# A change to a kernel

A Trainium2 kernel in raw Bass. Each change is traced through the code before it is run; then its result is given, and at the end why.

## The inputs

From the reference program:

~~~python
D_MODEL = 2048
BATCH = 1
SEQ = 256
DEPTH = 1
MIX_WIDTH = D_MODEL
RWKV_WIDTH = MIX_WIDTH // 2
RWKV_HEAD = 64
RWKV_HEADS = RWKV_WIDTH // RWKV_HEAD
DECAY_LORA = 64
AAA_LORA = 64
GATE_LORA = 160
RWKV_LN_EPS = 64e-5
ATT_WIDTH = MIX_WIDTH - RWKV_WIDTH
ATT_HEAD = 128
ATT_HEADS = ATT_WIDTH // ATT_HEAD
ATT_KV_HEADS = 2
IDX_HEADS = 16
IDX_HEAD = 64
TOPK_MAX = 256
Q_BLOCK = 128
ROPE_THETA = 500000.0
N_MEM = 256
CROSS_HEADS = 4
CROSS_HEAD = 128
D_FF = 4 * D_MODEL
NORM_EPS = 1e-5
RWKV_SPLITS = (RWKV_WIDTH, RWKV_WIDTH, RWKV_WIDTH, DECAY_LORA, AAA_LORA, GATE_LORA)
ATT_SPLITS = (ATT_WIDTH, ATT_KV_HEADS * ATT_HEAD, ATT_KV_HEADS * ATT_HEAD,
              IDX_HEADS * IDX_HEAD, IDX_HEAD, IDX_HEADS)
RWKV_COLS = sum(RWKV_SPLITS)
ATT_COLS = sum(ATT_SPLITS)
IN_COLS = RWKV_COLS + ATT_COLS
GRID_W = 64
CTX_LEN = 256
N_MIXERS = 3
N_MOD = 6
EPS = 1e-6
NEG_INF = -1e30
D_FF_2 = 5632
FFN_CONV = 3
CHUNK = 128
A_WIDTH = 2 * D_MODEL
A_GROUPS = 16
NA_HEADS = 16
def setup_inputs(seed=0):
    out = dict(first_inputs(seed))
    for name, value in second_inputs(seed + 1).items():
        if name != "x":
            out[name + "_2"] = value
    return out
def setup_inputs(seed=0):
    import zlib
    import numpy as np
    out = dict(_drawn_inputs(seed))
    spreads = {}
    factors = {'a0': 3.11,
     'k_k': 3.615,
     'lnx_w': 5.928,
     'lnx_b': 6.297,
     'norm_cross': 8.0,
     'norm_mem': 8.0,
     'norm_mlp': 7.546,
     'ffn_conv_b_2': 5.219}
    for name, (base, spread) in spreads.items():
        noise = np.random.default_rng([zlib.crc32(name.encode()), seed]).standard_normal(out[name].shape)
        drawn = base * np.exp(spread * noise) if base else spread * noise
        out[name] = jnp.asarray(drawn.astype(out[name].dtype))
    for name, factor in factors.items():
        out[name] = (out[name] * factor).astype(out[name].dtype)
    return out
~~~

## The kernel

This version passes the check below. Parts that the changes do not touch are left out, as marked.

~~~python
from contextlib import ExitStack
import numpy as np
import concourse.bass as bass
from concourse import mybir
F32 = mybir.dt.float32
F32R = mybir.dt.float32r
I32 = mybir.dt.int32
U8 = mybir.dt.uint8
ALU = mybir.AluOpType
ACT = mybir.ActivationFunctionType
AX_X = mybir.AxisListType.X
P = 128
T = 256
D = 2048
# ... lines 15 to 23 left out
EPS_1 = 1e-5
EPS_2 = 1e-6
# ... lines 26 to 29 left out
ADA_MLP = 128
ADA_UO = 64
ADA_V = 32
# ... lines 33 to 41 left out
NPAR = _n
# ... lines 43 to 50 left out
class Steps:
    def __init__(self, sems, names):
        self.sems, self.names, self.next = sems, names.split(), [0] * len(sems)
    def wait(self, eng, g, i, name):
        eng.wait_ge(self.sems[g], len(self.names) * i + self.names.index(name) + 1)
    def done(self, ins, g, name):
        assert self.names[self.next[g]] == name, (self.names[self.next[g]], name)
        self.next[g] = (self.next[g] + 1) % len(self.names)
        ins.then_inc(self.sems[g], 1)
def make_mixers(nc, at, sem, A, K, e):
# ... lines 61 to 81 left out
    def temps(name, shape, early, early_stride, late, late_stride):
        first, rest = lane(name + "_", shape, early, early_stride), lane(name, shape, late, late_stride)
# ... lines 84 to 166 left out
    def sync(sp):
        for g in lanes:
            sp.wait_ge(YD.sems[g], RWKV_ALL)
# ... lines 170 to 188 left out
    def early_swaps(sp, stream):
        stream(0, 16)
        sp.wait_ge(rt_zero, 3)
        sp.wait_ge(e["evac_done"], 8 + 4)
        for a in (0, CH):
            sp.dma_start(kd[a:a + CH, 0, :], proj[R_KI:R_KI + CH, T_KI, 1:TW]).then_inc(kd_in, 16)
            for to, fr in ((0, 8), (8, 0)):
                sp.dma_start(kd[a + to:a + to + 8, 1, :], proj[R_KI + fr:R_KI + fr + 8, T_KI, 1:TW]).then_inc(kd_in, 16)
        stream(16, 28)
        sp.wait_ge(e["evac_done"], 8 + 8)
        swap_rows(sp, "r0", T_QI)
        swap_rows(sp, "r1", T_QI + 2)
    def gpsimd(pool):
        k = [0]
        def link(ins):
            ins.then_inc(tab_p, 1)
            k[0] += 1
            pool.wait_ge(tab_p, k[0])
# ... lines 207 to 220 left out
        def swap_halves(name, tile, last):
            ID.wait(pool, 0, 0, last)
# ... lines 223 to 309 left out
    def scalar(act, split_first):
# ... lines 311 to 403 left out
        for g in lanes:
            act.wait_ge(YD.sems[g], RWKV_ALL)
# ... lines 406 to 454 left out
        def d(name, ins, chain=False):
# ... lines 456 to 523 left out
        def jd(name, ins, chain=False):
# ... lines 525 to 619 left out
    def pd(dve, i, g, name, ins, chain=False):
# ... lines 621 to 672 left out
    def vector(dve, split_first):
# ... lines 674 to 678 left out
        def cd(i, g, name, ins, chain=False):
# ... lines 680 to 687 left out
        def first(i):
# ... lines 689 to 726 left out
        def yd_(i, g, name, ins, chain=False):
# ... lines 728 to 760 left out
        def hd_(name, ins, chain=False):
# ... lines 762 to 895 left out
    def tensor(pe):
# ... lines 897 to 914 left out
        def first(i):
# ... lines 916 to 1114 left out
    return dict(sync=sync, early_swaps=early_swaps, gpsimd=gpsimd, scalar=scalar, vector=vector, tensor=tensor, loads=loads,
                late_loads=late_loads, lora_act=lora_act, index_scalar=index_scalar,
                index_vector=index_vector, index_tensor=index_tensor, lo=HD.sems[0], lo_all=len(HD.names))
# ... lines 1118 to 1174 left out
        self.n0, self.g0, self.lens, self.iters, self.S = n0, g0, lens, iters, sum(lens)
# ... lines 1176 to 1185 left out
def build(nc, A, out):
# ... lines 1187 to 1189 left out
    def sems(names):
        return [sem(x) for x in names.split()]
# ... lines 1192 to 1194 left out
    K = 1024
    def at(name, shape, off, dt=F32, end=None):
        size = 4
        for d in shape[1:]:
            size *= d
        assert off + size <= (room if end is None else end), (name, off, size)
        return nc.alloc_sbuf_tensor_at(name, shape, dt, offset=base + off)
    O_RAW, O_HI, O_LO, O_XN, O_ACT, O_P = 16 * K, 32 * K, 48 * K, 64 * K, 96 * K, 128 * K
    O_KV = O_P + (48 * TW * 4 + 31) // 32 * 32
    O_ADA = O_KV + 8 * K
    O_PAR = O_ADA + 8 * K
    O_TMP = O_PAR + (NPAR * 4 + 31) // 32 * 32
# ... lines 1207 to 1241 left out
    ssq = at("ssq", [P, 2, 8], O_TMP + 11 * K + 736)
    scr = at("scr", [P, 16], O_TMP + 11 * K + 800)
    nfg = at("nfg", [P, DC], O_TMP + 11 * K + 928)
    nt = at("nt", [P, 8, 2], O_TMP + 11 * K + 864)
# ... lines 1246 to 1248 left out
    fin = at("fin", [P, 2, D], O_P + 16 * K)
    hn = at("hn", [P, 2, 4, P], O_P)
    xs = at("xs", [P, DC, 2, P], O_P + 8 * K)
    nfrow = at("nfrow", [P, DC, P], O_P + 24 * K)
# ... lines 1253 to 1258 stand in the diff
        c = COL[name] + j
        return par[:, bass.ds(c, n)] if not isinstance(c, int) else par[:, c:c + n]
# ... lines 1261 to 1263 left out
    for name, it, lens in [("w_in", 6, [8, 8]), ("mix_out", 1, [8] * 4), ("k", 1, [8]), ("q", 1, [8]),
                           ("v", 1, [8]), ("o", 1, [2] * 4), ("mlp", 4, [8] * 8), ("a_v", 4, [8, 8]), ("a_uo", 2, [8] * 8),
                           ("ffn", 2, [8] * 12), ("ffn_tail", 1, [8] * 6 + [6] * 4)]:
        L[name] = Lin(n, g, lens, it)
        n += it * sum(lens)
# ... lines 1269 to 1271 left out
    AHEAD = {"mix_out": "k", "k": "q", "q": "v", "v": "o", "o": "mlp", "mlp": "a_v", "a_v": "a_uo", "a_uo": "ffn",
             "ffn": "ffn_tail"}
    FED = ("w_in", "mlp", "a_v", "ffn")
    primed = lambda nm: 2 * RING if nm in FED else RING if nm in AHEAD.values() else int(nm == "mix_out")
    LATE = ("v", "o", "mlp", "a_uo")
    THEN = {"o": "mlp", "mlp": "a_v", "a_uo": "ffn"}
# ... lines 1278 to 1281 left out
    hi_done, lo_done, slot_used, tile_done, hl_done, evac_done = sems(
        "hi_done lo_done slot_used tile_done hl_done evac_done")
    ada_sum, mod_done, c_in, c_done, r_kept = sems("ada_sum mod_done c_in c_done r_kept")
    par_in, const_in, mem_in, mix_in, out_in = sems("par_in const_in mem_in mix_in out_in")
    sq_done, ss_done, stat_done, rt_done, rs_done, rstd_done = sems(
        "sq_done ss_done stat_done rt_done rs_done rstd_done")
    rs2_done, spread_done, xp_done, xh_done, xn_ready = sems("rs2_done spread_done xp_done xh_done xn_ready")
# ... lines 1289 to 1295 stand in the diff
    y_done, y_sum, s_done, pads = sems("y_done y_sum s_done pads")
    NORM = {nm: k for k, nm in enumerate(["mix", "mem", "cross", "mlp", "final", "g0", "g1", "out"])}
    SQ, k = {}, 0
    for nm, c in [("mix", 16), ("mem", 16), ("cross", 16), ("mlp", 16)]:
        SQ[nm] = (k, k + c)
        k += c
    XP = {nm: 16 * k for k, nm in enumerate(["mix", "mem", "cross", "mlp", "g0", "g1"])}
# ... lines 1303 to 1315 stand in the diff
        if b == 0:
            eng.wait_ge(tile_done, 3 * lin.group(i, g) + 3)
        else:
            eng.wait_ge(slot_used, lin.slot(i, lin.ends[g]) + RING)
    stat_bank = {nm: L[ph].bank(0, 0) for nm, ph in [("mix", "w_in"), ("mlp", "mlp")]}
    stat_bank["mem"], stat_bank["cross"] = L["mix_out"].bank(0, 1), L["q"].bank(0, 0)
    SPREADS = ["mix", "mlp"]
# ... lines 1323 to 1329 stand in the diff
    loaded = []
    def preload(act, func):
# ... lines 1332 to 1336 left out
    mixer = make_mixers(nc, at, sem, A, K, dict(O_HI=O_HI, O_ACT=O_ACT, O_KV=O_KV, proj=proj, par=par,
                                                col=col, one=one, ps=ps, ident=ident, act_in=act_in,
                                                evac_done=evac_done, apart=apart, preload=preload, memx=memx, mem_in=mem_in, par_in=par_in,
                                                O_HL=O_TMP, O_RAW=O_RAW, O_ADA=O_ADA, xn_ready=xn_ready, sh_done=sh_done,
                                                p_done=8 + 4 * 12))
    norm_after = {"mlp": L["mlp"].g0}
    FT = {"ffn": 0, "ffn_tail": 64}
    FC = {"ffn": 0, "ffn_tail": 32}
# ... lines 1345 to 1356 left out
    def cross_exponentials(act):
        for k in range(4):
            XD.wait(act, 0, 0, f"ng{k}")
            for b in range(2):
                XA.done(act.activation(sx[:, k, b, :], score_of(k)[:, b, :], ACT.Exp, bias=stx[:, k, b:b + 1],
                                       scale=nt[:, 7, b:b + 1], accum_out=stx[:, k, 2 + b:3 + b]), 0, f"e{k}{b}")
# ... lines 1363 to 1365 left out
    def cross_high(act, k):
        XT.wait(act, 0, 0, f"o{k}")
        XA.done(act.activation(act_in[:, k, 0:T], ps[:, out_bank(k), 0:T], ACT.Copy), 0, f"h{k}")
# ... lines 1369 to 1391 left out
    def cross_low(dve, k):
        XA.wait(dve, 0, 0, f"h{k}")
        XD.done(dve.tensor_tensor(act_in[:, k, T:2 * T], ps[:, out_bank(k), 0:T], act_in[:, k, 0:T].bitcast(F32), ALU.subtract),
                0, f"lo{k}")
# ... lines 1396 to 1425 left out
    v_summed, v_root, v_scaled, w_scaled, mixed, shaped = sems("v_summed v_root v_scaled w_scaled mixed shaped")
# ... lines 1427 to 1430 left out
    def rstd_scalar(act):
        preload(act, ACT.Sqrt)
        act.wait_ge(v_summed, 2)
        act.activation(avs[:, 2, :], avs[:, 1, :], ACT.Sqrt, scale=-2.0).then_inc(v_root, 1)
        act.wait_ge(v_summed, 6)
        act.wait_ge(mix_in, 32)
        for k in range(4):
            w = slice(4 * k, 4 * k + 4)
            act.activation(wsr[0][:, w, :], wst[:, w, :], ACT.Copy, scale=avs[:, 3, 0:1]).then_inc(w_scaled, 1)
    def rstd_vector(dve):
        n = [0]
        def link(ins):
            ins.then_inc(v_summed, 1)
            n[0] += 1
            dve.wait_ge(v_summed, n[0])
        total, half_x, root, y, y2 = (avs[:, k, :] for k in range(5))
# ... lines 1447 to 1467 left out
    def mixing(pe, g, s):
# ... lines 1469 to 1475 left out
        pe.wait_ge(evac_done, 8 + 4 * (uo.g0 + g))
# ... lines 1477 to 1484 left out
    def _(sp):
        for q in range(4):
            sp.dma_start(h[:, 4 * q:4 * q + 4, :], A["xT"][:, 4 * q:4 * q + 4, :]).then_inc(x_in[q], 16)
        def load(n, r):
            sp.wait_ge(lo_done, n + 1)
            sp.dma_start(raw[:, r, :], A["stream"][bass.ds(n, 1), :, :].rearrange("a p c -> (a p) c"))\
              .then_inc(w_landed[r], 16)
        def load_ada(m, r):
            sp.wait_ge(ada_sum, m + 1)
# ... lines 1494 to 1499 left out
        first = L["mix_out"].n0
        mixer["early_swaps"](sp, stream)
        stream(28, first)
        mixer["sync"](sp)
        for r in range(RING):
            load(first + r, r)
        sp.wait_ge(mixer["lo"], mixer["lo_all"])
        def stream_with_ada(n0, m0, count):
            with sp.Fori(0, (count - 4) // 4) as q:
# ... lines 1509 to 1515 left out
        mlp, a_v, uo = L["mlp"], L["a_v"], L["a_uo"]
        stream(first + 4, mlp.n0 + 4)
        stream_with_ada(mlp.n0, 0, ADA_MLP)
        stream(a_v.n0, a_v.n0 + 4)
        stream_with_ada(a_v.n0, ADA_MLP, ADA_V)
        stream(uo.n0, uo.n0 + 68)
# ... lines 1522 to 1532 stand in the diff
        pool.memset(zero[:, :], 0.0).then_inc(cols_zero, 1)
        pool.memset(ones[:, :], 1.0).then_inc(cols_zero, 1)
        def sum_squares(nm):
            n0 = SQ[nm][0]
            if NORM[nm] > 0 and nm != "mem":
                pool.wait_ge(stat_done, 1 if nm == "cross" else NORM[nm])
            if nm == "mem":
                pool.wait_ge(stat_done, 1)
                pool.sem_inc(ss_done, 1)
            for m in range(n0, SQ[nm][1] - (0 if nm in ("mem", "cross") else 4)):
# ... lines 1543 to 1546 left out
                acc, new, first = (ssm, sqm[:, q % 4, :], q == 0) if nm == "mem" else (ss, tt[:, q % 4, :], q == 0)
                if first:
# ... lines 1549 to 1552 left out
        sum_squares("mem")
        sum_squares("cross")
        sum_squares("mlp")
    @block.scalar
    def _(act):
# ... lines 1558 to 1561 left out
        def split(lin):
            def f(i, p):
# ... lines 1564 to 1566 left out
                act.activation(whi[:, r, :], raw[:, r, :], ACT.Copy).then_inc(hi_done, 1)
            return f
        def half(lin, i, g, t, last=False):
            tile_wait(act, lin, i, g, 3 if last else t)
            act.wait_ge(evac_done, lin.tile(i, g, t) + 5)
            act.activation(hl[:, t, :], ps[:, lin.bank(g, t), T:2 * T], ACT.Copy).then_inc(hl_done, 2 if last else 1)
# ... lines 1573 to 1577 left out
        def norm(nm):
# ... lines 1579 to 1581 left out
            act.activation(y, x, ACT.Sqrt, scale=-2.0).then_inc(rs_done, n)
        def prepare(nm, shift=None, chunks=range(DC), ahead=None):
# ... lines 1584 to 1590 left out
        def scale_piece(nm, k):
            a, b = PIECES[k]
            act.activation(xs[:, a:b, 1, :], ht[:, a:b, 1, :], ACT.Copy, scale=nt[:, 5 if nm == "g0" else 4, 1:2]).then_inc(scaled_a, 1)
        def turned_high(nm, ahead):
            act.wait_ge(rstd_done, RS[nm])
            for j in range(DC):
# ... lines 1597 to 1601 left out
                act.activation(xn[:, j, 0:T], tt[:, j % 4, :], ACT.Copy).then_inc(xh_done, 1)
        def residual(nm, i, down):
            def f(g):
                def q(t):
                    j = 4 * (g - down) + t
                    act.wait_ge(h_sum, HS[nm][0] + 16 * i + j + 1)
# ... lines 1608 to 1610 left out
        def token_residual(nm, lin, i, g, b):
# ... lines 1612 to 1620 left out
            else:
                act.wait_ge(h_sum, HS[nm][0] + 8 * i + 2 * q + b + 1)
            act.activation(junk, ht[:, 4 * q:4 * q + 4, b, :], ACT.Square, accum_out=sst[:, 0, b, q:q + 1]).then_inc(sqt_done, 1)
            if nm == "mlp":
                act.wait_ge(hn_done, 2 * q + b + 1)
                junk = tt[:, 2 * b:2 * b + 2, :].rearrange("p a (c f) -> p (a c) f", f=P)
                act.activation(junk, hn[:, b, :, :], ACT.Square, accum_out=sst[:, 1, b, q:q + 1]).then_inc(sqt_done, 1)
        def gate_copies(lin, k):
            for t in range(4):
                act.wait_ge(gate_turned, 4 * k + t + 1)
                act.activation(gate_row[:, 4 * t:4 * t + 4, :], ps[:, lin.bank(1 - k, t), :].rearrange("p (a f) -> p a f", f=P), ACT.Copy)\
                   .then_inc(gate_done, 1)
# ... lines 1633 to 1636 left out
        def high(nm, i, m):
            act.wait_ge(r_done, AI[nm] + 16 * i + m + 1)
            act.activation(act_in[:, m, 0:T], tt[:, m % 4, :], ACT.Copy).then_inc(ah_done, 1)
        def run(nm, evac, aside=None, early=None):
            lin = L[nm]
            schedule(unrolled if nm in ("w_in", "a_v", "a_uo") else loop, lin.iters, lin.lens, split(lin), lambda i, g, t: evac(lin, i, g, t),
                     primed(nm), split(L[AHEAD[nm]]) if nm in AHEAD and nm not in LATE else None, aside, nm in TAIL_FIRST, early,
                     split(L[THEN[nm]]) if nm in THEN else None, 3 if nm == "o" else 2)
# ... lines 1645 to 1680 left out
        act.dma_start(one(cbc[:, :, :]), A["crow"].to_broadcast([P, D])).then_inc(c_in, 16)
# ... lines 1682 to 1691 left out
        def cross_norm(i, p):
            if p == CROSS_AT:
                norm("cross")
            if 5 <= p <= 8:
                act.wait_ge(slot_used, L["k"].n0 + RING)
                for j in range(4 * (p - 5), 4 * (p - 4)):
                    act.wait_ge(h_sum, HS["mix_out"][0] + j + 1)
# ... lines 1699 to 1707 left out
        run("q", half, early=tables)
        cross_exponentials(act)
        def values(lin, i, g, b):
# ... lines 1711 to 1716 left out
            act.activation(vx[:, :, b, :], ps[:, lin.bank(0, 2 * b), :].rearrange("p (a c) -> p a c", a=4), ACT.Copy)\
               .then_inc(evac_done, 2)
            act.sem_inc(hl_done, 2)
        def copies(i, p):
            if p in (5, 6):
                cross_copy(act, p - 5)
            if p == 8:
                split(L["o"])(0, 0)
                cross_copy(act, 2)
# ... lines 1726 to 1735 stand in the diff
            if p == 9:
                split(L["mlp"])(0, 3)
# ... lines 1738 to 1740 left out
            for j in range(j0, j0 + 4):
                act.wait_ge(evac_done, L["o"].tile(0, j // 4, j % 4) + 9)
                act.activation(xn[:, j, 0:T], h[:, j, :], ACT.Identity, bias=zero[:, :], scale=col("norm_mlp", j)).then_inc(xh_done, 1)
            squares(h, tt, SQ["mlp"][0], range(j0, j0 + 4))
        run("o", lambda lin, i, g, t: None, gained)
# ... lines 1746 to 1748 left out
        act.dma_start(nfrow[:, :, :].rearrange("p a f -> p (a f)"), A["nfrow"].to_broadcast([P, D])).then_inc(nf_in, 16)
# ... lines 1750 to 1754 left out
        def root(i, p):
            if isinstance(i, int) and (i, p) == (0, 8):
# ... lines 1757 to 1763 stand in the diff
                        act.activation(h[:, j:j + 2, :].rearrange("p a f -> p (a f)"), ps[:, L["mlp"].bank(k, t), :], ACT.Copy)\
                           .then_inc(conv_done, 1)
        run("mlp", mlp, turn_h, early=root)
        norm("final")
        turned_high("g0", split(L["a_v"]))
# ... lines 1769 to 1785 left out
        run("a_v", a_v)
# ... lines 1787 to 1804 left out
        def ffn(nm, up):
            def f(lin, i, g, t):
                if g >= up:
                    return token_residual(nm, lin, i, g, t)
                k4 = FT[nm] + 4 * (len(lin.lens) - 4) * i + 4 * g
                def middle(t):
                    act.wait_ge(evac_done, lin.tile(i, g, t) + 9)
                    apart(act)
                    a = FC[nm] + 16 * i + 2 * g + t % 2
                    c = COL["conv"] + 8 * a + 4 * (t // 2)
                    w = lambda q: par[:, c + q:c + q + 1] if isinstance(c, int) else par[:, bass.ds(c + q, 1)]
                    act.activation(yc[:, t, :], zc[:, t, 1:T + 1], ACT.Identity, bias=w(3), scale=w(1))\
                       .then_inc(y_done, 1)
                def gate(t):
                    if t < 2:
                        act.wait_ge(y_sum, 2 * (k4 + t) + 2)
                        act.activation(yc[:, t, :], yc[:, t, :], ACT.Silu).then_inc(s_done, 1)
                def hi(t):
                    if t >= 2:
                        high(nm, i, 2 * g + t - 2)
                staged(t, lambda t: half(lin, i, g, t), middle, gate, hi)
            return f
        def gate_beside(i, p):
            if (i, p) == (0, 17):
                gate_copies(L["ffn"], 1)
                act.wait_ge(ada_sum, 4 + 192)
                act.dma_start(fgrow[:, :, :].rearrange("p a f -> p (a f)"), A["fgrow"].to_broadcast([P, D])).then_inc(fg_in, 16)
        run("ffn", ffn("ffn", 8), gate_beside)
        def root_beside(i, p):
            if p == 57:
                preload(act, ACT.Sqrt)
        run("ffn_tail", ffn("ffn_tail", 6), root_beside)
# ... lines 1837 to 1845 stand in the diff
        dve.sem_inc(evac_done, 8)
        dve.sem_inc(ada_sum, 4)
# ... lines 1848 to 1857 left out
        def sum_ada(n):
            q, half, r = n // 2, n % 2, n % 4
            dve.wait_ge(ada_landed[r], 16 * (n // 4) + 16)
            if half:
                dve.wait_ge(ada_sum, n + 4)
            dve.tensor_tensor_reduce(ada_land[r], ada_land[r], cbc[:, half, :], 1.0,
                                     mod[:, q:q + 1] if half else col("ada_b", q), ALU.mult, ALU.add, mod[:, q:q + 1])\
               .then_inc(ada_sum, 1)
        def sum_two_slots_on(n0):
            def f(i, p):
                if p % 2 and p < 67 and (p, n0 + 32 * i) not in ((65, 96), (65, ADA_MLP + 32)):
                    if p == 5:
                        sum_ada(n0 + 32 * i)
                    sum_ada(n0 + 32 * i + (p - 3) // 2)
            return f
        def add(lin, i, g, t, dst, count=1):
            dve.wait_ge(hl_done, lin.tile(i, g, t) + 1)
            dve.tensor_tensor(dst, ps[:, lin.bank(g, t), 0:T], hl[:, t, :], ALU.add).then_inc(evac_done, count)
        def norm(nm, eps, eps_then=None):
            n = 1 if eps_then is None else 2
# ... lines 1878 to 1883 stand in the diff
            if nm in norm_after:
                dve.wait_ge(evac_done, 8 + 4 * norm_after[nm])
            wide = nm == "mem"
            half_x, root, y, sq = ((nx[:, 0, :], nx[:, 1, :], rstd[:, :], nx[:, 1, :]) if wide else
                                   (nt[:, k:k + n, :] for k in range(0, 8, 2)))
            def link(ins):
                ins.then_inc(rstd_done, 1)
# ... lines 1891 to 1908 stand in the diff
            link(dve.tensor_tensor(sq, y, y, ALU.mult))
            link(dve.tensor_tensor(sq, sq, half_x, ALU.mult))
            link(dve.scalar_tensor_tensor(y, sq, 1.5, y, ALU.add, ALU.mult))
            assert RS["g0" if n == 2 else nm] == links[0]
        def scale_of(nm):
            return ps[:, spread_bank[nm], 0:T]
        def prepare(nm, src, gain, shift=None, chunks=range(DC), ahead=None):
            dst, x = xn, sqm if nm == "mem" else tt
            def low(j):
                dve.wait_ge(xh_done, XP[nm] + j + 1)
                s = zero[:, :] if shift is None else mod[:, shift + j:shift + j + 1]
                dve.scalar_tensor_tensor(dst[:, j, T:2 * T], x[:, j % 4, :], s, dst[:, j, 0:T].bitcast(F32),
                                         ALU.add, ALU.subtract).then_inc(xn_ready, 1)
            for j in chunks:
                r = rstd[:, :] if nm == "mem" else scale_of(nm)
# ... lines 1924 to 1929 left out
                if j:
                    low(j - 1)
                if ahead and j in range(2, 15, 2) and (nm == "mix" or j > 4):
                    ahead(0, j // 2)
            if j == DC - 1:
                low(j)
        def scale_piece(nm, k):
            a, b = PIECES[k]
            dve.tensor_scalar(xs[:, a:b, 0, :], ht[:, a:b, 0, :], nt[:, 5 if nm == "g0" else 4, 0:1], None, ALU.mult)\
               .then_inc(scaled_d, 1)
        def turned_prepare(nm, gain, shift, ahead):
            def low(j):
                dve.wait_ge(xh_done, XP[nm] + j + 1)
                dve.tensor_tensor(xn[:, j, T:2 * T], tt[:, j % 4, :], xn[:, j, 0:T].bitcast(F32), ALU.subtract).then_inc(xn_ready, 1)
            for j in range(DC):
                for k in PIECE_AT.get(j, ()):
                    scale_piece(nm, k)
                dve.wait_ge(turned, TN[nm] + j + 1)
                if j >= 4:
# ... lines 1949 to 1955 stand in the diff
            low(DC - 1)
        def residual(nm, i, down):
            def f(g):
                def q(t):
                    m = 4 * (g - down) + t
                    dve.wait_ge(ss_done, SQ_AT[nm] + max(0, m - 3))
                    add(L[nm], i, g, t, tt[:, t, :])
                    dve.wait_ge(evac_done, L[nm].tile(i, g, t) + 9)
# ... lines 1964 to 1973 stand in the diff
                dve.wait_ge(conv_done, 8)
            else:
                dve.wait_ge(gate_done, 4 if nm == "a_uo" else 8)
            if sums_h(nm, i):
                dve.wait_ge(sqt_done, SQT[HS[nm][1]] - 8 + 2 * q if nm != "mlp" else 4 * q)
            token_wait(dve, lin, i, g, b)
            if nm == "mlp":
                dve.tensor_tensor(hq, hq, y, ALU.add).then_inc(evac_done, 2)
                if sums_h(nm, i):
# ... lines 1983 to 1990 left out
            if nm == "ffn_tail":
                dve.wait_ge(fg_in, 16)
                dve.wait_ge(h_sum, HS[nm][0] + 2 * q + b + 1)
                dve.tensor_tensor(fin[:, b, 512 * q:512 * q + 512].rearrange("p (a f) -> p a f", f=P), hq,
                                  fgrow[:, 4 * q:4 * q + 4, :], ALU.mult).then_inc(hn_done, 1)
        def low(nm, i, m):
            dve.wait_ge(ah_done, AI[nm] + 16 * i + m + 1)
            dve.tensor_tensor(act_in[:, m, T:2 * T], tt[:, m % 4, :], act_in[:, m, 0:T].bitcast(F32), ALU.subtract)\
               .then_inc(ai_ready, 1)
        def run(nm, evac, aside=None, early=None):
            lin = L[nm]
            schedule(unrolled if nm in ("w_in", "mlp", "a_v", "a_uo") else loop, lin.iters, lin.lens, split(lin), lambda i, g, t: evac(lin, i, g, t),
                     primed(nm), split(L[AHEAD[nm]]) if nm in AHEAD and nm not in LATE else None, aside, nm in TAIL_FIRST, early,
                     split(L[THEN[nm]]) if nm in THEN else None, 3 if nm == "o" else 2)
# ... lines 2005 to 2013 left out
        def w_in(lin, i, g, t):
            def mix(t):
# ... lines 2016 to 2027 left out
        run("w_in", w_in, lambda i, p: mixer["index_vector"](dve, 16 * i + p))
# ... lines 2029 to 2031 left out
        def mem_norm(i, p):
            if p == MEM_AT:
                norm("mem", EPS_1)
            if MEM_AT < p <= MEM_AT + DC:
                prepare("mem", memx, lambda j: col("norm_mem", j), None, [p - MEM_AT - 1])
        run("mix_out", lambda lin, i, g, t: residual("mix_out", i, 0)(g)(t), mem_norm)
        def cross_norm(i, p):
            if p == CROSS_AT:
                norm("cross", EPS_1)
            if 5 <= p <= 8:
                for j in range(4 * (p - 5), 4 * (p - 4)):
                    dve.wait_ge(xh_done, XP["cross"] + j + 1)
                    dve.scalar_tensor_tensor(act_in[:, j, T:2 * T], h[:, j, :], col("norm_cross", j), act_in[:, j, 0:T].bitcast(F32),
                                             ALU.mult, ALU.subtract).then_inc(xn_ready, 1)
        run("k", lambda lin, i, g, t: add(lin, i, g, t, kv[:, t, :]), cross_norm)
        dve.sem_inc(xp_done, 16)
        run("q", lambda lin, i, g, t: add(lin, i, g, t, qx[:, t, :]))
        cross_softmax(dve)
        def output_splits(i, p):
            if p == 8:
# ... lines 2052 to 2061 stand in the diff
            tile_wait(dve, lin, i, g, t)
            dve.tensor_tensor(h[:, j, :], h[:, j, :], ps[:, lin.bank(g, t), 0:T], ALU.add).then_inc(evac_done, 1)
        def gained(i, p):
# ... lines 2065 to 2073 left out
        run("o", o, gained)
# ... lines 2075 to 2077 left out
        def mlp(lin, i, g, t):
# ... lines 2079 to 2085 left out
            if g < 4:
                staged(t, up, lambda t: low("mlp", i, 4 * g + t))
# ... lines 2088 to 2090 left out
        def beside_mlp(i, p):
            if (i, p) == (0, 8):
                norm("mlp", EPS_1)
            if (i, p) == (0, 9):
                dve.wait_ge(spread_done, SPREADS.index("mlp") + 1)
                dve.tensor_copy(rstd[:, :], scale_of("mlp")).then_inc(r_kept, 1)
                dve.wait_ge(r_kept, 1)
            sum_two_slots_on(0)(i, p)
            if (i, p) == (3, 40):
                modulation(64, 16, "g0")
                dve.tensor_tensor(nfg[:, :], mod[:, 96:96 + DC], col("norm_final", 0, DC), ALU.mult).then_inc(mod_done, 1)
        def modulation(n, gain, nm):
            dve.wait_ge(ada_sum, 4 + n)
            dst = 96 if nm == "g0" else 96 + DC
            k = 1 if nm == "g0" else 3
            dve.scalar_tensor_tensor(mod[:, dst:dst + DC], mod[:, gain:gain + DC], 1.0, col("norm_" + nm, 0, DC),
                                     ALU.add, ALU.mult).then_inc(mod_done, 1)
            dve.wait_ge(mod_done, k)
        run("mlp", mlp, early=beside_mlp)
# ... lines 2110 to 2120 stand in the diff
                   .then_inc(h_normed, 1)
        run("a_v", lambda lin, i, g, t: None, final_norm)
        dve.wait_ge(h_normed, 8)
        rstd_vector(dve)
        def a_uo(lin, i, g, t):
            def u(t):
                add(lin, i, g, t, tt[:, t, :])
            def times_s(t):
# ... lines 2129 to 2131 left out
                v = vmix[:, 16 * i + m, :] if isinstance(i, int) else one(vmix[:, bass.ds(16 * i + m, 1), :])
                dve.tensor_tensor(tt[:, t, :], tt[:, t, :], v, ALU.mult).then_inc(r_done, 1)
            if g < 4:
                staged(t, u, times_s, lambda t: low("a_uo", i, 4 * g + t))
            else:
                token_residual("a_uo", lin, i, g, t)
        def beside(i, p):
            for k, (g, s) in enumerate(MIX_AT):
                if (i, p) == (0, 8 * g + s + 4):
                    shape(dve, k)
        def modulated(i, p):
            if i == 1:
                sum_two_slots_on(ADA_MLP)(i, p)
                if p == 40:
                    modulation(160, 64, "g1")
# ... lines 2147 to 2153 stand in the diff
        def ffn(nm, up):
            def f(lin, i, g, t):
                if g >= up:
                    return token_residual(nm, lin, i, g, t)
                k4 = FT[nm] + 4 * (len(lin.lens) - 4) * i + 4 * g
                def z(t):
                    add(lin, i, g, t, zc[:, t, 1:T + 1])
                def taps(t):
                    a = FC[nm] + 16 * i + 2 * g + t % 2
                    c = COL["conv"] + 8 * a + 4 * (t // 2)
                    w = lambda q: par[:, c + q:c + q + 1] if isinstance(c, int) else par[:, bass.ds(c + q, 1)]
                    dve.wait_ge(y_done, k4 + t + 1)
                    dve.scalar_tensor_tensor(yc[:, t, :], zc[:, t, 0:T], w(0), yc[:, t, :], ALU.mult, ALU.add)\
                       .then_inc(y_sum, 1)
                    dve.wait_ge(y_sum, 2 * (k4 + t) + 1)
                    dve.scalar_tensor_tensor(yc[:, t, :], zc[:, t, 2:T + 2], w(2), yc[:, t, :], ALU.mult, ALU.add)\
                       .then_inc(y_sum, 1)
                def product(t):
                    if t >= 2:
                        m = 2 * g + t - 2
                        dve.wait_ge(s_done, (2 * (len(lin.lens) - 4) * i + FT[nm] // 2) + 2 * g + t - 1)
                        dve.wait_ge(y_sum, 2 * (k4 + t) + 2)
                        dve.tensor_tensor(tt[:, m % 4, :], yc[:, t - 2, :], yc[:, t, :], ALU.mult).then_inc(r_done, 1)
                def lo(t):
                    if t >= 2:
# ... lines 2179 to 2191 stand in the diff
        def group(lin, i, g, x, ready, aside=None, tiles=4):
            p0, n = lin.ends[g] - lin.lens[g], lin.lens[g]
# ... lines 2194 to 2287 left out
        def turn(nm, js):
            for j in js:
                if j < DC:
                    pe.wait_ge(scaled_a, SN[nm] + piece_of(j) + 1)
                    pe.wait_ge(scaled_d, SN[nm] + piece_of(j) + 1)
                    if j >= 4:
                        pe.wait_ge(xp_done, XP[nm] + j - 3)
# ... lines 2295 to 2300 stand in the diff
            for m in range(DC):
                ins = pe.transpose(ps[:, lin.bank(g + 1, m // 4), (m % 4) * P:(m % 4 + 1) * P],
                                   mod[:, at + m:at + m + 1].to_broadcast([P, P]), ident[:, :])
                if m % 4 == 3:
                    ins.then_inc(gate_turned, 1)
        def run(nm, x, ready, aside=None):
            lin = L[nm]
            def body(i, _):
                for g in range(len(lin.lens)):
                    xx, rd = (x(g), ready(i, g)) if callable(x) else (x, ready)
                    group(lin, i, g, xx, rd, aside)
            for i in range(lin.iters):
                body(i, i == lin.iters - 1)
        def stat(nm, after=None):
            b = stat_bank[nm]
            pe.wait_ge(ss_done, SQ[nm][1] - (0 if nm in ("mem", "cross") else 4))
            if after is not None:
                pe.wait_ge(evac_done, 4 * after + 2)
            if nm == "mem":
# ... lines 2320 to 2333 left out
        def spread(nm):
            b = spread_bank[nm]
            pe.wait_ge(rstd_done, RS[nm])
# ... lines 2337 to 2356 left out
        def mem_norm(g, s):
# ... lines 2358 to 2364 left out
            if (g, s) == (2, 0):
                pe.wait_ge(rt_done, NORM["mem"] + 1)
        run("mix_out", act_in, None, mem_norm)
        def cross_norm(g, s):
            if (g, s) == (0, 5):
                stat("cross", L["q"].g0)
        group(L["k"], 0, 0, xn, (xn_ready, XP["mem"]), cross_norm)
        pe.wait_ge(rt_done, NORM["cross"] + 1)
        run("q", act_in, (xn_ready, XP["cross"]))
# ... lines 2374 to 2382 left out
        def mlp_norm(i):
            def f(g, s):
                if (i, g, s) == (0, 0, 4):
                    pe.wait_ge(evac_done, 8 + 4 * L["mlp"].g0)
                    stat("mlp")
                if (i, g, s) == (0, 0, 7):
                    spread("mlp")
# ... lines 2390 to 2396 stand in the diff
                                o = (j % 2) * T + b * P
                                ins = pe.transpose(ps[:, L["mlp"].bank(k, j // 2 % 4), o:o + P], h[:, j, b * P:(b + 1) * P], ident[:, :])
                            if j % 2:
                                ins.then_inc(conv_turned, 1)
                    if (i, g, s) == (0, k + 2, 0):
                        pe.wait_ge(conv_done, 4 * k + 4)
# ... lines 2403 to 2410 left out
        pe.wait_ge(evac_done, 8 + 4 * L["a_v"].g0)
        turn("g0", range(4))
        lin = L["a_v"]
        for i in range(lin.iters):
# ... lines 2415 to 2421 stand in the diff
                turn_gate(uo, 4, 32)
            if (g, s) == (5, 0):
                pe.wait_ge(gate_done, 4)
# ... lines 2425 to 2430 left out
                                   beside_uo if i == 0 else None)
        pe.wait_ge(evac_done, 8 + 4 * L["ffn"].g0)
# ... lines 2433 to 2439 stand in the diff
                pe.wait_ge(gate_done, 8)
        for nm in ("ffn", "ffn_tail"):
            lin, up = L[nm], TOKEN_DOWN[nm]
            for i in range(lin.iters):
                begin = nm == "ffn" and i == 0
                for g in range(len(lin.lens)):
                    if g < up:
                        group(lin, i, g, xn, (xn_ready, XP["g1"]) if begin and g == 0 else None, beside_ffn if begin else None)
# ... lines 2448 to 2563 left out
~~~

## The check

Each version is built for the chip and then run in the instruction-level simulator with its race detector on. The run must end, and the outputs must be finite and agree with the reference within bounds. A version can fail by a data race, a semaphore race, a deadlock, NaN or inf, wrong values, a read of memory that it has not written, or a refusal by the build. The simulator fills memory that was never written with NaN and refuses most reads of bytes that still belong to an earlier tile.

## Change 1, to the kernel above

~~~diff
--- before.py
+++ after.py
@@ -1253,6 +1253,7 @@
     fgrow = at("fgrow", [P, DC, P], O_P + 32 * K)
     gate_row = at("gate_row", [P, DC, P], O_P + 40 * K, end=O_KV)
     sst = at("sst", [P, 2, 2, 4], O_PAR + 4 * (COL["spare"]))
+    sbase = at("sbase", [P, 2, 2], O_TMP + 11 * K + 608)
     ht = h[:, :, :].rearrange("p j (b f) -> p j b f", b=2)
     ps = ctx.enter_context(nc.psum_tensor("ps", [P, 8, 512], F32))
     def col(name, j=0, n=1):
@@ -1289,7 +1290,7 @@
     h_sum, r_done, ah_done, ai_ready, g_done, v_done = sems("h_sum r_done ah_done ai_ready g_done v_done")
     cols_zero, h_normed, fin_done = sems("cols_zero h_normed fin_done")
     nf_in, fg_in, hn_done, sqt_done, scaled_a, scaled_d, turned = sems("nf_in fg_in hn_done sqt_done scaled_a scaled_d turned")
-    conv_turned, conv_done, gate_turned, gate_done = sems("conv_turned conv_done gate_turned gate_done")
+    conv_turned, conv_done, gate_turned, gate_done, based = sems("conv_turned conv_done gate_turned gate_done based")
     x_t, x_a, x_d = sems("x_t x_a x_d")
     mb_done, sh_done, omu_done = sems("mb_done sh_done omu_done")
     m_t, m_a, m_d = sems("m_t m_a m_d")
@@ -1303,13 +1304,14 @@
     HS = {"mix_out": (0, "cross"), "a_uo": (16, "g1"), "ffn": (32, "out"), "ffn_tail": (48, "out")}
     SQ_AT = {"mix_out": SQ["cross"][0], "o": SQ["mlp"][0], "mlp": SQ["mlp"][1]}
     SQT = {"final": 16, "g1": 24, "out": 32}
+    OUT = [(0, 0, 512, 0), (1, 0, 512, 1), (0, 512, 512, 0), (0, 1024, 1024, 0), (1, 512, 1024, 1), (1, 1536, 512, 0)]
     TOKEN_DOWN = {"mlp": 4, "a_uo": 4, "ffn": 8, "ffn_tail": 6}
     NEXT = {"g0": "a_v", "g1": "ffn"}
     TN = {"g0": 0, "g1": DC}
     SN = {"g0": 0, "g1": 5}
     piece_of = lambda j: 0 if j == 0 else 1 if j < 4 else 1 + j // 4
     PIECES = [(0, 1), (1, 4), (4, 8), (8, 12), (12, 16)]
-    PIECE_AT = {0: (0, 1), 1: (2,), 5: (3,), 9: (4,)}
+    PIECE_AT = {0: (0, 1), 2: (2,), 5: (3,), 9: (4,)}
     def turned_at(nm, j):
         return ps[:, L[NEXT[nm]].bank(1, j % 4), 0:T]
     def token_wait(eng, lin, i, g, b):
@@ -1323,7 +1325,7 @@
     spread_bank = {nm: 4 - 4 * (stat_bank[nm] // 4) + 1 for nm in SPREADS}
     stat_bank["mlp"] = L["mlp"].bank(1, 0)
     spread_bank["mlp"] = stat_bank["mlp"] + 2
-    RS = {"mix": 4, "mem": 8, "cross": 12, "mlp": 16, "g0": 23, "g1": 28, "out": 33}
+    RS = {"mix": 4, "mem": 8, "cross": 12, "mlp": 16, "g0": 22, "g1": 26, "out": 30}
     def sums_h(nm, i):
         return nm != "ffn" and isinstance(i, int) and i == L[nm].iters - 1
     AI = {"mlp": 0, "a_uo": 64, "ffn": 96, "ffn_tail": 128}
@@ -1522,11 +1524,10 @@
         sp.wait_ge(mixed, 16)
         stream_with_ada(uo.n0 + 64, ADA_MLP + ADA_V, ADA_V)
         stream(L["ffn"].n0, NSLOT)
-        for q in range(2):
-            for b in range(2):
-                sp.wait_ge(scaled_d if b == 0 else scaled_a, 10 + q + 1)
-                sp.dma_start(out[b, :, q * 1024:(q + 1) * 1024], fin[:, b, q * 1024:(q + 1) * 1024]).then_inc(out_in, 16)
-        sp.wait_ge(out_in, 64)
+        for k, (b, c, n, e) in enumerate(OUT):
+            sp.wait_ge(scaled_d if e == 0 else scaled_a, 10 + sum(x[3] == e for x in OUT[:k]) + 1)
+            sp.dma_start(out[b, :, c:c + n], fin[:, b, c:c + n]).then_inc(out_in, 16)
+        sp.wait_ge(out_in, 16 * len(OUT))
     @block.gpsimd
     def _(pool):
         pool.memset(proj[:, :, 0:1], 0.0).then_inc(cols_zero, 1)
@@ -1726,10 +1727,9 @@
                 cross_copy(act, 3)
                 split(L["o"])(0, 1)
         run("v", values, copies)
-        cross_high(act, 0)
+        for k in range(4):
+            cross_high(act, k)
         split(L["o"])(0, 2)
-        for k in range(1, 4):
-            cross_high(act, k)
         split(L["o"])(0, 3)
         preload(act, ACT.Sqrt)
         def gained(i, p):
@@ -1757,7 +1757,7 @@
                 norm("mlp")
         def turn_h(i, p):
             for k in range(2):
-                if isinstance(i, int) and (i, p) == (0, 8 * k + 17):
+                if isinstance(i, int) and (i, p) == (0, 8 * k + 16):
                     for t in range(4):
                         act.wait_ge(conv_turned, 4 * k + t + 1)
                         j = 8 * k + 2 * t
@@ -1837,9 +1837,10 @@
         norm("out")
         act.wait_ge(rstd_done, RS["out"])
         act.wait_ge(hn_done, 8 + 8)
-        for q in range(2):
-            v = fin[:, 1, q * 1024:(q + 1) * 1024]
-            act.activation(v, v, ACT.Copy, scale=nt[:, 4, 1:2]).then_inc(scaled_a, 1)
+        for b, c, n, e in OUT:
+            if e == 1:
+                v = fin[:, b, c:c + n]
+                act.activation(v, v, ACT.Copy, scale=nt[:, 4, b:b + 1]).then_inc(scaled_a, 1)
     @block.vector
     def _(dve):
         dve.sem_inc(lo_done, RING)
@@ -1878,6 +1879,8 @@
             tokens = nm in SQT
             if tokens:
                 dve.wait_ge(sqt_done, SQT[nm])
+                last = lambda k: sst[:, k, :, 3]
+                dve.wait_ge(based, {"final": 3, "g1": 5, "out": 7}[nm])
             else:
                 dve.wait_ge(stat_done, NORM[nm] + n)
                 b = stat_bank[nm]
@@ -1891,18 +1894,16 @@
                 links[0] += 1
                 dve.wait_ge(rstd_done, links[0])
             if tokens:
-                total = nt[:, 2:2 + n, :]
-                link(dve.tensor_reduce(total, sst[:, 0:n, :, :], AX_X, ALU.add))
-                x = total[:, 0, :]
+                ins = dve.scalar_tensor_tensor(nt[:, 0, :], last(0), -0.5 / D, sbase[:, 0, :], ALU.mult, ALU.add)
             else:
                 x = ps[:, b, 0:T] if wide else ps[:, b:b + 2, 0]
-            ins = dve.tensor_scalar(half_x if n == 1 else nt[:, 0, :], x, -0.5 / D, -0.5 * eps, ALU.mult, ALU.add)
+                ins = dve.tensor_scalar(half_x, x, -0.5 / D, -0.5 * eps, ALU.mult, ALU.add)
             if n == 1:
                 ins.then_inc(rt_done, 1)
             else:
                 ins.then_inc(rstd_done, 1)
                 links[0] += 1
-                link(dve.tensor_scalar(nt[:, 6, :], total[:, 1, :], -0.5 / D, None, ALU.mult))
+                link(dve.scalar_tensor_tensor(nt[:, 6, :], last(1), -0.5 / D, sbase[:, 1, :], ALU.mult, ALU.add))
                 dve.scalar_tensor_tensor(nt[:, 1, :], nt[:, 0, :], eps_then, nt[:, 6, :], ALU.mult, ALU.add).then_inc(rt_done, 2)
             dve.wait_ge(rs_done, NORM[nm] + n)
             link(dve.reciprocal(y, root))
@@ -1949,7 +1950,9 @@
                     dve.wait_ge(xn_ready, XP[nm] + j - 3)
                 dve.tensor_scalar(tt[:, j % 4, :], turned_at(nm, j), gain(j), mod[:, shift + j:shift + j + 1], ALU.mult, ALU.add)\
                    .then_inc(xp_done, 1)
-                if j:
+                if j == 0:
+                    low(0)
+                elif j > 1:
                     low(j - 1)
                 if j in range(4, 15, 2):
                     ahead(0, j // 2)
@@ -1964,10 +1967,21 @@
                     dve.tensor_tensor(h[:, m, :], h[:, m, :], tt[:, t, :], ALU.add).then_inc(h_sum, 1)
                 return q
             return f
+        def base_sums(nm):
+            of = HS[nm][1] if nm != "mlp" else "final"
+            n, eps, k = (2, EPS_1, 0) if of == "final" else (1, EPS_2, 3 if of == "g1" else 5)
+            dve.wait_ge(sqt_done, SQT[of] - (4 if of == "final" else 2))
+            dve.tensor_reduce(sbase[:, 0:n, :], sst[:, 0:n, :, 0:3], AX_X, ALU.add).then_inc(based, 1)
+            dve.wait_ge(based, k + 1)
+            dve.tensor_scalar(sbase[:, 0, :], sbase[:, 0, :], -0.5 / D, -0.5 * eps, ALU.mult, ALU.add).then_inc(based, 1)
+            if n == 2:
+                dve.tensor_scalar(sbase[:, 1, :], sbase[:, 1, :], -0.5 / D, None, ALU.mult).then_inc(based, 1)
         def token_residual(nm, lin, i, g, b):
             if b > 1:
                 return
             q = g - TOKEN_DOWN[nm]
+            if sums_h(nm, i) and (q, b) == (3, 0):
+                base_sums(nm)
             y = ps[:, lin.bank(g, 2 * b), :].rearrange("p (a f) -> p a f", f=P)
             hq = ht[:, 4 * q:4 * q + 4, b, :]
             if nm == "mlp":
@@ -2052,10 +2066,9 @@
                 split(L["o"])(0, 0)
                 split(L["o"])(0, 1)
         run("v", lambda lin, i, g, t: None, output_splits)
-        cross_low(dve, 0)
+        for k in range(4):
+            cross_low(dve, k)
         split(L["o"])(0, 2)
-        for k in range(1, 4):
-            cross_low(dve, k)
         split(L["o"])(0, 3)
         def o(lin, i, g, t):
             j = 4 * g + t
@@ -2110,11 +2123,12 @@
         norm("final", EPS_1, EPS_2)
         dve.wait_ge(mod_done, 2)
         turned_prepare("g0", lambda j: nfg[:, j:j + 1], 0, split(L["a_v"]))
-        sum_ada(ADA_MLP - 1)
         def final_norm(i, p):
             if p % 2:
-                sum_ada(ADA_MLP + 8 * i + (p - 5) // 2)
-            elif i < 1:
+                sum_ada(ADA_MLP - 1 + 8 * i + (p - 5) // 2)
+            elif (i, p) == (3, 18):
+                sum_ada(ADA_MLP + ADA_V - 1)
+            elif i == 1:
                 q, b = (p - 6) // 4, (p - 6) // 2 % 2
                 hq = ht[:, 4 * q:4 * q + 4, b, :]
                 dve.scalar_tensor_tensor(hq, hq, nt[:, 4, b:b + 1], nfrow[:, 4 * q:4 * q + 4, :], ALU.mult, ALU.mult)\
@@ -2147,7 +2161,6 @@
         run("a_uo", a_uo, beside, modulated)
         norm("g1", EPS_2)
         turned_prepare("g1", lambda j: mod[:, 96 + DC + j:97 + DC + j], 48, split(L["ffn"]))
-        sum_ada(ADA_MLP + 2 * ADA_V - 1)
         dve.memset(zc[:, :, 0:1], 0.0).then_inc(pads, 1)
         dve.memset(zc[:, :, T + 1:T + 2], 0.0).then_inc(pads, 1)
         dve.wait_ge(pads, 2)
@@ -2179,13 +2192,17 @@
                         low(nm, i, 2 * g + t - 2)
                 staged(t, z, taps, product, lo)
             return f
-        run("ffn", ffn("ffn", 8))
+        def last_sum(i, p):
+            if (i, p) == (0, 9):
+                sum_ada(ADA_MLP + 2 * ADA_V - 1)
+        run("ffn", ffn("ffn", 8), last_sum)
         run("ffn_tail", ffn("ffn_tail", 6))
         norm("out", EPS_2)
         dve.wait_ge(hn_done, 16)
-        for q in range(2):
-            v = fin[:, 0, q * 1024:(q + 1) * 1024]
-            dve.tensor_scalar(v, v, nt[:, 4, 0:1], None, ALU.mult).then_inc(scaled_d, 1)
+        for b, c, n, e in OUT:
+            if e == 0:
+                v = fin[:, b, c:c + n]
+                dve.tensor_scalar(v, v, nt[:, 4, b:b + 1], None, ALU.mult).then_inc(scaled_d, 1)
     @block.tensor
     def _(pe):
         pe.sem_inc(slot_used, RING)
@@ -2295,6 +2312,8 @@
                     for b in range(2):
                         ins = pe.transpose(turned_at(nm, j)[:, b * P:(b + 1) * P], xs[:, j, b, :], ident[:, :])
                     ins.then_inc(turned, 1)
+        def turns_before(s):
+            return () if s == 0 else range(4, 8) if s == 1 else (2 * s + 4, 2 * s + 5)
         def turn_gate(lin, g, at):
             pe.wait_ge(evac_done, 8 + 4 * lin.group(0, g))
             pe.wait_ge(ada_sum, 4 + 2 * (at + DC))
@@ -2390,7 +2409,7 @@
                 if (i, g, s) == (0, 1, 0):
                     pe.wait_ge(r_kept, 1)
                 for k in range(2):
-                    if (i, g, s) == (0, k + 1, 3):
+                    if (i, g, s) == (0, k + 1, 4):
                         pe.wait_ge(evac_done, 8 + 4 * (L["mlp"].g0 + k + 1))
                         for j in range(8 * k, 8 * k + 8):
                             for b in range(2):
@@ -2415,7 +2434,7 @@
             for g in range(2):
                 first = i + g == 0
                 group_by_token(lin, i, g, xn, (xn_ready, XP["g0"]) if first else None,
-                               (lambda g, s: turn("g0", (2 * s + 4, 2 * s + 5))) if first else None)
+                               (lambda g, s: turn("g0", turns_before(s))) if first else None)
         def beside_uo(g, s):
             mixing(pe, g, s)
             if (g, s) == (4, 3):
@@ -2433,7 +2452,7 @@
         turn("g1", range(4))
         def beside_ffn(g, s):
             if g == 0:
-                turn("g1", (2 * s + 4, 2 * s + 5))
+                turn("g1", turns_before(s))
             if (g, s) == (1, 3):
                 turn_gate(L["ffn"], 1, 80)
             if (g, s) == (2, 0):
~~~

### Trace

1. The hunks in order.
 - `sbase` [P,2,2] F32, 16 bytes at O_TMP + 11K + 608; new semaphore `based`.
 - `OUT` list of six output pieces; `PIECE_AT` moves piece 2 from j=1 to j=2.
 - `RS` becomes g0 22, g1 26, out 30.
 - SP: six output DMAs, waits on `scaled_d`/`scaled_a`, `out_in` 96.
 - ACT: `cross_high` 0..3 before slot 2's split; `turn_h` at p = 8k+16; final scaling by `OUT`.
 - DVE norm: reads `sst[...,3]` and `sbase` in place of a full reduce; `low` order changed; `base_sums` added.
 - DVE: `cross_low` reordered; `sum_ada` indices in `final_norm` shifted, the h scaling moved to i==1; the last ada sum moved to ffn (0,9); output by `OUT`.
 - PE: `turns_before`; conv transposes at s=4 in place of s=3; the a_v and ffn asides use `turns_before`.

2. Space. `sbase` takes bytes 608..624 of that block. The printed neighbours are ssq 736..800, scr 800..864, nt 864..928 and nfg 928..992, with no overlap. Lines 1207 to 1241 are left out, so other tenants of 608..624 cannot be judged.

3. `OUT` coverage. b=0: 0..512, 512..1024, 1024..2048. b=1: 0..512, 512..1536, 1536..2048. Complete. The DVE pieces are k=0,2,3,5, and SP waits for `scaled_d` 11,12,13,14; the ACT pieces are k=1,4, with waits for 11,12. Both semaphores stand at 10 after two norms of five pieces. Six DMAs give 96. DVE waits `hn_done` 16 and its own links, ACT waits `rstd_done` 30. Closed.

4. Norm links. For "final": ins 1, nt[6] 1, then reciprocal and three more, 4: total 6, 16→22. "g1": 4, →26. "out": 4, →30. These match `RS`. `nt[:,1,:]` reads nt[0] and nt[6] after a link that waits on both. `x` is unset for tokens but is read only in the else branch. The arithmetic: last·(−0.5/D) + (sum of the other three·(−0.5/D) − 0.5·eps) equals the old value. Closed.

5. `base_sums`. "final" waits `sqt_done` 16−4=12; q=0..2 with b=0,1 and two squares each gives 12. "g1" waits 22, "out" 30. The old wait in `token_residual` at q=3 is 12, 24−8+6=22 or 32−8+6=30, so nothing new blocks. `based` goes 1 (waited), 2, 3; then 4 (waited), 5; then 6 (waited), 7. Norm waits 3, 5, 7. The same-engine read after write, which the Trainium skill's VectorE page says needs a semaphore despite the DRAIN, has one each time. The reduce reads q 0..2, and ACT writes q=3 only after a later DVE `evac_done`, `h_sum` or `hn_done`. Closed.

6. Turned norm. Can PE and DVE block each other? DVE: j=0 then low(0); j=1 no low; j=2 low(1); j=3 low(2); j=4 low(3); ... ; j=15 low(14); then low(15). All sixteen appear once and in order. PE has turned 0..3. By the two-chunks-per-slot reading, s=0 needs low(1), reached at j=2 with turned 3. s=1 transposes 4..7: j=7 needs `xp_done` XP+4, given at DVE j=3, and piece 2, scaled at j=2. DVE j=4 then needs turned 5, given. Middle trip: s=3 transposes 10, 11, needs xp 8, reached at DVE j=7. Last: s=5 transposes 14, 15; s=6 starts at 16, which `if j < DC` drops. j=4 reuses tt slot 0 after `xn_ready` XP+1, low(0). No cycle in the printed lines; the body of `group_by_token` is left out.

7. Cross reorder. `cross_high(k)` waits for PE `o{k}`, and `cross_low(k)` waits `h{k}`; the slot 2 split follows on both engines. Whether PE needs slot 2 before o3 depends on lines 2374 to 2382, left out; the printed `run("o", ...)` on ACT and DVE comes after all four on each. No fault shown.

8. Conv move. ACT now waits `conv_turned` at p=16, and PE gives it at (0,1,4), slot 12, after `evac_done` 8+4(g0+1), which is group 0 evacuated. Whether ACT's halves of group 0 are all issued before its aside at p=16 depends on `schedule`, left out. Open, not used.

9. `final_norm`, the index shift. In the version that passes, which p values occur? The even branch at i=0 must give `h_normed` 8 with q=(p−6)//4 in 0..3 and b=(p−6)//2%2, so p=6,8,...,20, p=18 among them. The odd branch gives 128+8i+(p−5)//2; after the explicit 127, the sums 128..159 need p=5,...,19 in every i. In particular 159 = 128+24+7 comes only from (3,19). The a_v run therefore has an aside at (3,19).

10. New sums. i=0: p=5 → 127, p=7 → 128, ..., p=19 → 134. i=1: p=5 → 135. i=3: p=5 → 127+24 = 151, ..., p=17 → 157, p=19 → 158. The new branch is `elif (i, p) == (3, 18): sum_ada(ADA_MLP + ADA_V - 1)`, n=159. In order of p the calls are 157 (p=17), 159 (p=18), 158 (p=19). So 159 comes ahead of 158.

11. Does `sum_ada` tolerate that? For n=159, half=1, so it issues `dve.wait_ge(ada_sum, n + 4)`, that is 163. `ada_sum` starts with `dve.sem_inc(ada_sum, 4)` and gains 1 per sum. At this point the sums 0..157 are done: 4+158 = 162. The 163rd increment belongs to sum 158, issued by the same DVE stream after this wait. The other printed uses of `ada_sum` are waits: SP `m + 1`, PE, ACT and DVE's own in `modulation`. The value stays at 162.

12. Is there another source of the 163rd increment, or could p=18 follow p=19? The passing version needs `ada_sum` to be exactly n+4 at each odd n, and other waits such as `4 + 192` agree with 4 plus one per sum, so there is no spare increment. The odd sums must run in ascending p within an iteration. The body of `schedule` is left out; only an aside that ran 18 after 19 in the last iteration would escape, and neither the ascending odd sums nor the even branch suggests that. DVE therefore stops at this wait, with PE, ACT and SP soon waiting on it.

13. The rest, briefly. The h scaling at i==1 runs p=6..20 again and gives 8 before `dve.wait_ge(h_normed, 8)`; ACT's reads of ht for xs were passed through `turned` 16, which DVE has waited on. Whether nfrow's bytes survive until i==1 depends on left-out placements. Sum 191 at ffn (0,9) follows 190 and needs 195 = 4+191, met.

14. Ranking. The certain item is the self-wait of DVE in a_v: `ada_sum` at 162 against 163, on every schedule in which asides run in order of p. The open items (the `sbase` bytes, p=16 in mlp) are only possibilities. The forecast is a deadlock in the last a_v iteration.

Verdict before the run: it deadlocks (chance of passing: 5 in 100).

### Result

The version deadlocked.

~~~text
DeadlockException: Deadlock detected!
simulate(): machine quiescent with 27 timeline(s) still parked — deadlock:
  core 0 I-10061: parked on SemWait { wait: SyncWait { sync_type: semaphore, id: 118, ant_name: Some("ada_sum"), wait_mode: sem_ge_imm, wait_value: Some(163), wait_reg: None }, receive_overhead_ns: 7 }
  core 0 I-23032: parked on SemWait { wait: SyncWait { sync_type: semaphore, id: 113, ant_name: Some("lo_done"), wait_mode: sem_ge_imm, wait_value: Some(488), wait_reg: None }, receive_overhead_ns: 29 }
[cut]
~~~

## Trying a fix

Steps 10 and 11 found it: I-10061, parked on `ada_sum` for 163, matches `sum_ada(159)`, called at (3, 18) ahead of sum 158. The repair calls sum 159 straight after sum 158 at (3, 19), an aside the passing version already used for 159.

~~~diff
--- before.py
+++ after.py
@@ -2127,6 +2127,6 @@
             if p % 2:
                 sum_ada(ADA_MLP - 1 + 8 * i + (p - 5) // 2)
-            elif (i, p) == (3, 18):
-                sum_ada(ADA_MLP + ADA_V - 1)
+                if (i, p) == (3, 19):
+                    sum_ada(ADA_MLP + ADA_V - 1)
             elif i == 1:
                 q, b = (p - 6) // 4, (p - 6) // 2 % 2
~~~

Sum 158 raises `ada_sum` to 163, which sum 159 then finds; its increment gives 164. Its load, by `load_ada`, needs only 160, so no new cycle appears. Sum 191 in `ffn` follows 190 and needs no mending. The remaining risk lies in later lines that the deadlock hid: `base_sums` for `g1` and `out`, the second turned norm and the `OUT` pieces. Their printed counts agree, which favours a pass. Chance of passing: 80 in 100.

The patched version passed the check.

The run confirms the order 158, then 159, and finds nothing in the later lines that the deadlock hid; the patched version was not run on a chip. The patch cures the fault and adds no wait. It gives up the separate slot that the change had given sum 159, so (3, 19) now carries two sums. A call straight after `run("a_v", lambda lin, i, g, t: None, final_norm)` would also follow 158; that was not tried.

## Why change 1 failed

The deciding rule comes from the code: an odd sum n waits for n + 4, and `ada_sum` holds 4 plus one per sum, so n sums must be issued earlier on DVE. Before the change the index rose with p, and no `sum_ada` call stood between two odd slots. The Trainium skill's PSUM page calls the VectorE queue strict FIFO, so on a chip the kernel would hang there too (not run).

The trace in hindsight. The forecast before the first run was right, and by the real cause; steps 9 to 11 decided it, and they hold.

Step 12 inferred ascending p from the passing version, since the body of `schedule` is left out; the parked wait bears it out. Its "exactly n+4" says too much: the wait is for at least n + 4, so the waits alone do not show that no increment is spare. Steps 2, 6, 7, 8 and 13 left doubts on unprinted lines: the tenants of the `sbase` bytes, `group_by_token`, slot 2 of "o", `turn_h` at p=16 and nfrow's lifetime. The patched version keeps all of those edits, so the simulator finds no fault in them; that settles nothing about the chip.

To carry over. When a change reorders calls that wait on a counting semaphore which only their own engine raises, list the calls in issue order and check that each wait is met by increments issued earlier on that engine.
